# A change to a kernel

A Trainium2 kernel in Tile. Each change is traced through the code before it is run; then its result is given, and at the end why.

## The inputs

From the reference program:

~~~python
D_MODEL = 1024
BATCH = 1
SEQ = 1024
DEPTH = 2
GRID_W = 64
CTX_LEN = 256
EPS = 1e-6
F_GROUPS = 4
F_GROUP_DIM = D_MODEL // 16
F_WIDTH = F_GROUPS * F_GROUP_DIM
M_HEADS = 4
M_HEAD_DIM = 3 * D_MODEL // 32
M_WIDTH = M_HEADS * M_HEAD_DIM
M_CHUNK = 64
K_CONV = 5
A_HEADS = 4
A_NOPE = 64
A_ROPE = 32
A_V = 3 * D_MODEL // 32
A_WIDTH = A_HEADS * A_V
Q_LORA = D_MODEL // 4
KV_LORA = D_MODEL // 8
Q_BLOCK = 128
ROPE_THETA = 10000.0
MLP_HIDDEN = 4 * D_MODEL
IN_WIDTHS = (F_WIDTH, M_WIDTH, M_WIDTH, M_WIDTH, M_WIDTH, 4 * M_HEADS, Q_LORA, KV_LORA, A_ROPE)
IN_WIDTH = F_WIDTH + 4 * M_WIDTH + 4 * M_HEADS + Q_LORA + KV_LORA + A_ROPE
MIX_WIDTH = F_WIDTH + M_WIDTH + A_WIDTH
kernel_name = "hybrid_fourier_mlstm_mla_dit_block"
_drawn_inputs = setup_inputs
def setup_inputs(seed: int = 0) -> dict:
    key = jax.random.key(seed)
    ks = jax.random.split(key, 24)
    nrm = lambda k, shape, s: jax.random.normal(k, shape, jnp.float32) * s
    gain = lambda k, shape: 1.0 + 0.02 * jax.random.normal(k, shape, jnp.float32)
    f_bias = jnp.linspace(3.0, 6.0, M_HEADS, dtype=jnp.float32)
    z = jnp.zeros((M_HEADS,), jnp.float32)
    gate_base = jnp.concatenate([z, f_bias, z, f_bias])
    return {
        "x": nrm(ks[0], (BATCH, SEQ, D_MODEL), 1.0),
        "c": nrm(ks[1], (BATCH, D_MODEL), 1.0),
        "ctx": nrm(ks[2], (BATCH, CTX_LEN, D_MODEL), 1.0),
        "c_ctx": nrm(ks[3], (D_MODEL,), 1.0),
        "w_mod": nrm(ks[4], (DEPTH, D_MODEL, 6 * D_MODEL), 0.5 * D_MODEL ** -0.5),
        "b_mod": nrm(ks[5], (DEPTH, 6 * D_MODEL), 0.01),
        "g_norm1": gain(ks[6], (DEPTH, D_MODEL)),
        "g_norm2": gain(ks[7], (DEPTH, D_MODEL)),
        "w_in": nrm(ks[8], (DEPTH, D_MODEL, IN_WIDTH), D_MODEL ** -0.5),
        "b_gates": gate_base[None, :] + nrm(ks[9], (DEPTH, 4 * M_HEADS), 0.1),
        "conv_qk": nrm(ks[10], (DEPTH, K_CONV, 2 * M_WIDTH), K_CONV ** -0.5),
        "g_mlstm": gain(ks[11], (DEPTH, M_WIDTH)),
        "g_q_norm": gain(ks[12], (DEPTH, Q_LORA)),
        "g_kv_norm": gain(ks[13], (DEPTH, KV_LORA)),
        "w_uq": nrm(ks[14], (DEPTH, Q_LORA, A_HEADS * (A_NOPE + A_ROPE)), Q_LORA ** -0.5),
        "w_ukv": nrm(ks[15], (DEPTH, KV_LORA, A_HEADS * (A_NOPE + A_V)), KV_LORA ** -0.5),
        "w_out": nrm(ks[16], (DEPTH, MIX_WIDTH, D_MODEL), MIX_WIDTH ** -0.5),
        "w_up": nrm(ks[17], (DEPTH, D_MODEL, MLP_HIDDEN), D_MODEL ** -0.5),
        "w_down": nrm(ks[18], (DEPTH, MLP_HIDDEN, D_MODEL), MLP_HIDDEN ** -0.5),
        "g_final": gain(ks[19], (D_MODEL,)),
    }
def setup_inputs(seed=0):
    import zlib
    import numpy as np
    out = dict(_drawn_inputs(seed))
    spreads = {}
    factors = {'ctx': 3.681,
     'g_norm1': 8.0,
     'g_norm2': 4.488,
     'g_mlstm': 8.0,
     'g_q_norm': 8.0,
     'g_kv_norm': 8.0,
     'g_final': 2.858}
    for name, (base, spread) in spreads.items():
        noise = np.random.default_rng([zlib.crc32(name.encode()), seed]).standard_normal(out[name].shape)
        drawn = base * np.exp(spread * noise) if base else spread * noise
        out[name] = __import__('jax').numpy.asarray(drawn.astype(out[name].dtype))
    for name, factor in factors.items():
        out[name] = (out[name] * factor).astype(out[name].dtype)
    return out
~~~

## The kernel

This version passes the check below. Parts that the changes do not touch are left out, as marked.

~~~python
from contextlib import ExitStack
import concourse.bass as bass
import concourse.tile as tile
from concourse import mybir
F32 = mybir.dt.float32
F32R = mybir.dt.float32r
I32 = mybir.dt.int32
AF = mybir.ActivationFunctionType
ALU = mybir.AluOpType
AX = mybir.AxisListType
PSUM = bass.MemoryType.PSUM
D = 1024
NL = 1024
NCX = 256
NT = NL + NCX
EPS = 1e-6
HID = 4096
BLK = [(0, 512, 0), (512, 512, 0), (1024, 256, 1)]
V_C, V_BM, V_G1, V_G2, V_GF, V_CV, V_GM, V_GQ, V_GK, V_BG = 0, 16, 112, 128, 144, 152, 212, 218, 222, 224
NV = 226
C_ID, C_CC, C_SS, C_MK, C_AR, C_RP, C_AC = 0, 128, 256, 384, 640, 1152, 2176
NCST = 2178
BIG = 1e30
RM = (0.5, 0.8)
GR = (2, 0, 2, 2, 2, 1)
RF = 0.18
LT = (3,)
PK0 = (1, 2, 4, 5, 7)
PK1 = (4, 5, 6)
PO = (7, 4, 0, 1, 5, 2, 3, 6)
UA = "GGV"
UL = "GGV"
FA = "V"
LF = "GV"
DA = "GVVV"
DL = "GV"
RQ = "MAAV"
NQ = (3, 8)
GU = 7
SE = ((1, 1), (1, 0))
GL = 100
TQ = 1
LNE = (0, 1)
GN = (2, 2, 2, 2)
GPT = ('VPVP',) * 4
UA0 = (0, 1)
PB = ((1, 4, 2), (2, 3, 2))
PTL = ("VG", "VGG")
TB = 2
O2 = 1
WO = ((), ("p",))
XQ = (0, 1)
KR = ((1, 0), (1, 0))
PSO = "gtm"
AQ = (6, 6, 1, 1)
RL = 5
KO = (2, 3, 4, 5, 6, 7, 0, 1)
XJ = (4, 6)
ML = (1, 1, 1, 1, 0, 1, 0, 1)
def build(tc, A, out, dbg=None):
    nc = tc.nc
    uid = [0]
    def nm(s):
        uid[0] += 1
        return f"{s}_{uid[0]}"
    seen, alias = {}, {}
    def T(pool, shape, dt=F32, tag=None, **kw):
        if tag in alias:
            tag, kw = alias[tag], {}
            if isinstance(tag, tuple):
                pool, tag = tag
        assert kw == seen.setdefault((id(pool), tag), kw) or not kw, tag
        kw = seen[(id(pool), tag)]
        return pool.tile(list(shape), dt, tag=tag, name=nm(tag), **kw)
    keep = []
    class Pools:
        def __init__(self):
            self.l = []
        def __call__(self, name, bufs=1, side="left", space=None):
            kw = dict(name=nm(name), bufs=bufs, reuse_waits="tile")
            if space is not None:
                kw["space"] = space
            else:
                kw["side"] = side
            cm = tc.tile_pool(**kw)
            p = cm.__enter__()
            keep.append(p)
            self.l.append(cm)
            return p
        def close(self):
            for cm in reversed(self.l):
                cm.__exit__(None, None, None)
            self.l = []
    V, S, G, PE = nc.vector, nc.scalar, nc.gpsimd, nc.tensor
    def f32(ap):
        return ap.bitcast(F32)
    dram = Pools()
    dp = dram("dram", space=bass.MemoryType.DRAM)
    def DT(name, shape):
        return T(dp, shape, F32, tag=name)
    cpool = Pools()
    cst = cpool("const")
    ident = T(cst, [128, 128], tag="cst")
    nc.sync.dma_start(ident, A["cst"][:, :128])
    vec = T(cst, [128, NV], tag="vec")
    nc.sync.dma_start(vec, A["vec"])
    ones = T(cst, [128, 128], tag="ones")
    V.memset(ones, 1.0)
    modT = [T(cst, [128, 2, 48], tag=f"mod{l}") for l in range(2)]
    Gm = [[T(cst, [128, 2, 8], tag=f"G{l}{i}") for i in range(2)] for l in range(2)]
# ... lines 111 to 114 left out
    def mm3(ps, lh, ll, rh, rl, first, last, rlast=0):
        PE.matmul(ps, lh, rh, start=first, stop=False)
        if rlast:
            PE.matmul(ps, ll, rh, start=False, stop=False)
            PE.matmul(ps, lh, rl, start=False, stop=last)
            return
        PE.matmul(ps, lh, rl, start=False, stop=False)
        PE.matmul(ps, ll, rh, start=False, stop=last)
    def split(dst, src, hi=None, lo=None):
        (hi or S).activation(dst[0], src, AF.Copy) if (hi is None or hi is S) else hi.tensor_copy(dst[0], src)
        (lo or G).tensor_tensor(dst[1], src, f32(dst[0]), ALU.subtract)
    ring = None
    hk = {}
    def behind(*names):
        st = ExitStack()
        for n in names:
            if n is not None:
                st.enter_context(tc.issue_after(hk[n].ins))
        return st
    NRING = 10
    wcnt = [0, 9]
    def wunit(src, f=None):
        f = T(ring, [128, 512], tag="wf", bufs=3) if f is None else f
        nc.sync.dma_start(f, src)
        r = T(ring, [128, 2, 512], F32R, tag="wr", bufs=NRING)
        wcnt[0] += 1
        split((r[:, 0], r[:, 1]), f, lo=V if wcnt[0] < wcnt[1] and wcnt[0] % 2 else G)
        return r
# ... lines 143 to 157 left out
    def rstd_bcast(ss, n, width, pool, psp, tag, eng=None):
# ... lines 159 to 161 left out
        for t in range(nt):
            hk["sum"] = PE.matmul(pa[:, t:t + 1], ss[:, t * 128:(t + 1) * 128], ones[:, 0:1], start=True, stop=True)
        v = T(pool, [128, 4], tag="rb_v")
        V.tensor_scalar(v[:, :nt], pa[:, :nt], 1.0 / width, EPS, ALU.mult, ALU.add)
        y = T(pool, [128, 4], tag="rb_y")
        rstd_small(y[:, :nt], v[:, :nt], nt, pool, eng=eng)
        pb = pt if n <= 256 else T(psp, [128, 512], tag=tag)
        for t in range(nt):
            hk["R"] = PE.matmul(pb[:, t * 128:(t + 1) * 128], y[:, t:t + 1].to_broadcast([128, 128]), ident, start=True, stop=True)
        return pb
    xs = [DT(f"xs{b}", [128, 8, BLK[b][1]]) for b in range(3)]
    dq = DT("dq", [384, NT])
# ... lines 174 to 186 left out
    def gemv_v(l, tiles, psp, tag, pool, wt):
        ga = T(cst, [128, 2, 48], tag="ga")
        for kh in range(2):
            cb = []
            for w in range(2):
                pc = T(psp, [128, 512], tag=tag)
                for t in range(4):
                    PE.matmul(pc[:, t * 128:(t + 1) * 128], cf[:, 4 * kh + t, w:w + 1].to_broadcast([128, 128]), ident, start=True, stop=True)
                cb.append(pc)
                yield
            for j in tiles:
                f = T(wt[0], [128, 512], tag=wt[1])
                nc.sync.dma_start(f, A["w_mt"][l, j, :, 512 * kh:512 * kh + 512])
                for w in range(2):
                    junk = T(cst, [128, 512], mybir.dt.bfloat16, tag="junk")
                    V.scalar_tensor_tensor(junk, f, 1.0, cb[w], ALU.mult, ALU.mult, accum_out=(ga, modT[l])[kh][:, w, j:j + 1])
                yield
        a, n = tiles[0], len(tiles)
        r = slice(a, a + n)
        m = modT[l][:, :, r]
        V.tensor_tensor(m, m, ga[:, :, r], ALU.add)
        V.tensor_tensor(m, m, vec[:, V_BM + 48 * l + a:V_BM + 48 * l + a + n].unsqueeze(1).to_broadcast([128, 2, n]), ALU.add)
        for i in range(2):
            if 8 + 24 * i in tiles:
                make_G(l, i)
        yield
    def pull(g, n):
        for _ in range(n):
            try:
                next(g)
            except StopIteration:
                return False
        return True
    def make_G(l, i, a=0, b=8):
        for w in range(2):
            sc = modT[l][:, w, 8 + 24 * i + a:8 + 24 * i + b]
            V.scalar_tensor_tensor(Gm[l][i][:, w, a:b], sc, 1.0, vec[:, (V_G1, V_G2)[i] + 8 * l + a:(V_G1, V_G2)[i] + 8 * l + b],
                                   ALU.add, ALU.mult)
    def accum_ss(ss, x, j, pool, n, eng=None):
        if j == 0:
            S.activation(ss[:, :n], x, AF.Square)
        else:
            sq = T(pool, [128, 512], tag="sq")
            S.activation(sq[:, :n], x, AF.Square)
            (eng or G).tensor_tensor(ss[:, :n], ss[:, :n], sq[:, :n], ALU.add)
    def modulate(l, i, b, xt, ss, h, pool, psp, tag):
        n, w = BLK[b][1], BLK[b][2]
        R = rstd_bcast(ss, n, D, pool, psp, tag)
# ... lines 235 to 245 left out
    def open_ring(sd):
        nonlocal ring
        ring = Pools()
        rp = ring("ring", side=sd)
        closer, ring = ring, rp
        return closer
    def open_big(sd, b):
        p = Pools()
        big[b] = p("big", side=sd)
        return p
    def h_tile(b):
        return T(big[b], [128, 2, 8, BLK[b][1]], F32R, tag=f"A{b}")
# ... lines 258 to 261 left out
    def open_ip(sd):
        p = Pools()
        e = p("ev", side=sd)
        w = p("wk", side=sd)
        seen[(id(e), "ev")] = dict(bufs=2)
        seen[(id(w), "gt")] = dict(bufs=2)
        alias["gst"] = alias["vo"] = alias["ev"] = (e, "ev")
        return p, w
# ... lines 270 to 279 left out
    def in_psum(order_="mtg"):
        p = Pools()
        q = {c: p("ps" + c, bufs=4 if c == "m" else 2, space=PSUM) for c in order_}
        return p, q["m"], q["t"], q["g"]
# ... lines 284 to 290 left out
    def load_x(b):
        t0, n, _ = BLK[b]
        if b:
            S.copy(xT[b][:, :, 0:1], modT[0][:, 0, XJ[b - 1]:XJ[b - 1] + 1].unsqueeze(1).to_broadcast([128, 8, 1]))
        for q in range(4):
            nc.sync.dma_start(xT[b][:, 2 * q:2 * q + 2], A["x"][:, 2 * q:2 * q + 2, t0:t0 + n])
# ... lines 297 to 307 left out
        if b == 0:
            R = rstd_bcast(ss[b], n, D, wk, pst, "t", eng=G)
# ... lines 310 to 313 left out
    def unit(l, u, own=None):
        return [wunit(A["w_in"][l, u, :, 2 * q:2 * q + 2, :].rearrange("p k m -> p (k m)"),
                      own[q // 2][:, q % 2] if isinstance(own, list) else xT[1][:, own + q] if own is not None else None).rearrange("p l (k m) -> p l k m", k=2) for q in range(4)]
    def mod0(b, ks):
        n, w = BLK[b][1], BLK[b][2]
        for k in ks:
            x, h = xT[b][:, k], hT[b]
            V.tensor_scalar(x, x, Gm[0][0][:, w, k:k + 1], modT[0][:, w, k:k + 1], ALU.mult, ALU.add)
            split((h[:, 0, k], h[:, 1, k]), x, lo=(G, V)[ML[k]])
# ... lines 323 to 325 left out
    def bcast_c():
        for w in range(2):
            for kh in range(2):
                pc = T(psm, [128, 512], tag="mm")
                for t in range(4):
                    PE.matmul(pc[:, t * 128:(t + 1) * 128], cf[:, 4 * kh + t, w:w + 1].to_broadcast([128, 128]), ident, start=True, stop=True)
                S.copy(cb[:, w, 512 * kh:512 * kh + 512], pc)
    gbuf = T(big[1], [128, 8, 1024], tag="A1")
    gcnt = [0]
    def gemv0(js, low, pat):
        pm = T(psg, [128, 512], tag="gv")
        for i, j in enumerate(js):
            f = gbuf[:, gcnt[0] % 8]
            gcnt[0] += 1
            if pat[i] == "P":
                nc.sync.dma_start(f, A["w_md"][j])
                with tc.high_priority(offset=-low):
                    for k in range(8):
                        PE.matmul(pm[:, 2 * j:2 * j + 2], f[:, k * 128:(k + 1) * 128], cf[:, k], start=k == 0, stop=k == 7)
                m = modT[0][:, :, j]
                V.tensor_tensor(m, pm[:, 2 * j:2 * j + 2], vec[:, V_BM + j:V_BM + j + 1].to_broadcast([128, 2]), ALU.add)
            else:
                nc.sync.dma_start(f, A["w_mt"][0, j])
# ... lines 349 to 372 left out
    for l in range(2):
# ... lines 374 to 384 left out
        def bpull(n):
            with tc.high_priority(offset=0):
                pull(gv, n)
        def fm(r, i, b):
            bpull(rate)
            n = BLK[b][1]
            ps = T(psm, [128, 512], tag="mm")
            sl = slice(i * 128, (i + 1) * 128)
            for k in range(8):
                w_ = r[k // 2]
                mm3(ps[:, :n], w_[:, 0, k % 2, sl], w_[:, 1, k % 2, sl], hT[b][:, 0, k, :], hT[b][:, 1, k, :], k == 0, k == 7, RL & 2)
            return ps
# ... lines 397 to 401 left out
        def fetch():
            if todo:
                ahead.append(unit(l, todo.pop(0)))
        def unit_(pre=True):
            if pre:
                fetch()
            return ahead.pop(0)
        nlow = 0
        def lownorm(r, tiles, b, g, dst):
# ... lines 411 to 423 left out
            R = rstd_bcast(s2, n, 128 * len(tiles), wk, pst, "t", eng=LNE[l] and G)
# ... lines 425 to 500 left out
        V.tensor_scalar(lf, ab, 2.0, None, ALU.add)
        V.reciprocal(lf, lf)
        V.tensor_tensor(ab, ab, lf, ALU.mult)
        zz = T(gp, [104, 128], tag="zz")
# ... lines 505 to 553 left out
        for d in range(2):
            nc.sync.dma_start(mc[64 * d:64 * d + 40, 0:1], dmb[40 * d:40 * d + 40])
            nc.sync.dma_start(mc[64 * d:64 * d + 40, 1:2], dnu[40 * d:40 * d + 40])
        nc.sync.dma_start(decb, ddc.to_broadcast([96, 80]))
        V.tensor_scalar(cm, cm, mc[:, 0:1], None, ALU.max)
        nc.sync.dma_start(dM, cm)
# ... lines 560 to 574 left out
        for n_, ti in enumerate((4, 5, 2, 3, 0, 1)):
            rate = GR[2 + n_ // 2]
            if ti % 2 == 0:
                r = unit_()
                if ti == 0:
                    ps = T(pst, [128, 512], tag="t")
                    for q, src in enumerate((a_, wkr, cm)):
                        PE.transpose(ps[:, 104 * q:104 * q + 104], src, ident[:104, :104])
                    for q, dst in enumerate((aT, wkT, flT)):
                        S.copy(dst, ps[:, 104 * q:104 * q + 104])
# ... lines 585 to 610 left out
        for b in ((0, 2, 1) if ctx_all else (2, 0, 1)):
            v_tiles(r, 1, b)
            p0 = tc.cur_priority
            if b < 2 or ctx_all:
                v_tiles(r1, 2, b)
        pull(gv, 1000)
        gpp.close()
        cv.close()
# ... lines 619 to 629 left out
        kp = mx("kp", side=side)
        atp = mx("at", side=side)
        f0 = mx("f0", side=side)
        psS = mx("psS", bufs=PB[l][0], space=PSUM)
        psV = mx("psV", bufs=1, space=PSUM)
        psM = mx("psM", bufs=PB[l][1], space=PSUM)
        lq = Pools()
        psL = lq("psL", bufs=PB[l][2], space=PSUM)
        def tok(ci):
            return slice(ci * 128, (ci + 1) * 128)
        def fourier(fo):
# ... lines 641 to 648 left out
            CC, SS = cc[:, 0], cc[:, 1]
            for i in range(2):
# ... lines 651 to 653 left out
                yt = T(fo, [128, NT], tag="yt")
                yield
                for (o, N, scl) in ((0, NL, 1.0), (NL, NCX, 2.0))[:2 if ctx_all else 1]:
                    lat = N == NL
                    H = N // 2
# ... lines 659 to 676 left out
                    else:
                        fl = [up, um]
                        sp_ = up[:, H:H + 1]
                    yield
                    ucs = []
                    for src, M in zip(fl, (CC, SS)):
                        ps = T(psL, [128, 512], tag="l")
                        for j in range(H // 128):
                            PE.matmul(ps[:, j * 128:(j + 1) * 128], src[:, j * 128:(j + 1) * 128], M, start=True, stop=True)
                        uc = T(fo, [128, 2, 512], F32R, tag="uc", bufs=2)
                        split((uc[:, 0, :H], uc[:, 1, :H]), ps[:, :H], lo=V)
                        ucs.append(uc)
                    uh = T(fo, [1, 2, 128], F32R, tag="uh")
                    ps = T(psL, [128, 512], tag="l")
                    PE.matmul(ps[0:1, 0:128], sp_, CC, start=True, stop=True)
                    split((uh[:, 0], uh[:, 1]), ps[0:1, :128], lo=V)
                    yield
                    pp = []
                    for q in range(2):
                        pa = T(psL, [128, 512], tag="l")
                        for e in ((1, 0) if lat else (0,)):
# ... lines 698 to 705 left out
                            if special:
                                nr = 256 if lat else H
                                PE.matmul(pa[:, cols], uh[:, 0], ar[:, :nr], start=False, stop=False)
                                PE.matmul(pa[:, cols], uh[:, 1], ar[:, :nr], start=False, stop=True)
                        pp.append(pa)
                    pa, pb = pp
                    bs = T(fo, [128, 512], tag="bs")
                    S.activation(bs[:, :H], pb[:, :H], AF.Copy, scale=scl)
                    fw = yt[:, o:o + H]
                    bw = yt[:, o + H + 1:o + N][:, ::-1]
                    if lat:
                        v2 = lambda a: a.rearrange("p (e r) -> p e r", e=2)
                        V.scalar_tensor_tensor(fw.rearrange("p (r e) -> p e r", e=2), v2(pa), scl, v2(bs), ALU.mult, ALU.subtract)
                        V.scalar_tensor_tensor(bw[:, 0::2], pa[:, 256:512], scl, bs[:, 256:512], ALU.mult, ALU.add)
                        V.scalar_tensor_tensor(bw[:, 1::2], pa[:, 1:256], scl, bs[:, 1:256], ALU.mult, ALU.add)
                    else:
                        V.scalar_tensor_tensor(fw, pa[:, :H], scl, bs[:, :H], ALU.mult, ALU.subtract)
                        V.scalar_tensor_tensor(bw, pa[:, 1:H], scl, bs[:, 1:H], ALU.mult, ALU.add)
                    pc = T(psL, [128, 512], tag="l")
                    nt = 2 if lat else 1
                    for j in range(nt):
                        for hl in range(2):
                            PE.matmul(pc[:, 0:2], ucs[0][:, hl, j * 128:(j + 1) * 128], acol, start=(j + hl == 0), stop=False)
                    for hl in range(2):
                        PE.matmul(pc[:, 0:2], uh[:, hl], acol[0:1, :], start=False, stop=hl == 1)
                    S.activation(yt[:, o + H:o + H + 1], pc[:, 0:1], AF.Copy, scale=scl)
                    yield
                nc.sync.dma_start(dy[sl, :nn], yt[:, :nn])
        def mlstm(mlp_):
            msk = T(mlp_, [128, 2, 128], tag="msk")
            nc.sync.dma_start(msk, A["cst"][:, C_MK:C_MK + 256].rearrange("p (d t) -> p d t", d=2))
            def load_v(ci):
                vc = T(mlp_, [128, 4, 97], tag="vc", bufs=2)
                G.memset(vc[:, :, 96:97], 1.0)
                nc.sync.dma_start(vc[:, :, 0:96], dv[tok(ci), 0:384].rearrange("t (h e) -> t h e", h=4))
                return vc
# ... lines 742 to 744 left out
            for p in range(9):
                for d in range(2):
# ... lines 747 to 751 left out
                    for h in range(4):
                        PE.transpose(ps[:, h * 96:(h + 1) * 96], kc[:, h, :], ident[:96, :96])
                    kt = T(mlp_, [128, 512], tag="tm", bufs=2)
                    S.copy(kt[:, :384], ps[:, :384])
                    wcol = wkT[:, 64 * d + ci:64 * d + ci + 31:10]
                    wv = T(mlp_, [128, 4, 128], tag="Mb", bufs=2)
                    G.tensor_tensor(wv[:, :, :97], vc, wcol.unsqueeze(2).to_broadcast([128, 4, 97]), ALU.mult)
                    pc = T(psL, [128, 512], tag="l")
                    for h in range(4):
                        PE.matmul(pc[:96, h * 97:(h + 1) * 97], kt[:, h * 96:(h + 1) * 96], wv[:, h, :97], start=True, stop=True)
                    C = T(mlp_, [96, 4, 128], tag=("qw", "Wb")[d], bufs=2)
                    pv = pc[:96, :388].rearrange("p (h e) -> p h e", h=4)
                    if p == 0:
                        S.copy(C[:, :, :97], pv)
# ... lines 766 to 770 left out
                    nc.sync.dma_start(dC[d, ci].rearrange("p (h e) -> p h e", h=4), C[:, :, :97])
                    yield
            def tail(ci, hs, mo):
                hsum = hs[0]
# ... lines 775 to 780 left out
                rstd_small(y4, v4, 4, mlp_)
                V.tensor_tensor(hsum, hsum, y4.unsqueeze(2).to_broadcast([128, 4, 96]), ALU.mult)
                hf = hsum.rearrange("p h e -> p (h e)")
                V.scalar_tensor_tensor(mo, mo, 1.0, hf, ALU.add, ALU.mult)
                pt = T(psL, [128, 512], tag="l")
                for i in range(3):
                    PE.transpose(pt[:, i * 128:(i + 1) * 128], mo[:, i * 128:(i + 1) * 128], ident)
                ym = T(mlp_, [128, 3, 128], tag="ym", bufs=2)
                for i in range(3):
# ... lines 790 to 792 left out
            for ci in range(10 if ctx_all else 8):
# ... lines 794 to 801 left out
                for h in range(4):
                    PE.matmul(sp[:, h * 128:(h + 1) * 128], kc[:, h, :], qc[:, h, :], start=True, stop=True)
                ssb = T(mlp_, [128, 512], tag="ssb")
                S.copy(ssb, sp)
                yield
                hs = []
                for d in range(2):
                    Mb = T(mlp_, [128, 4, 128], tag="Mb", bufs=2)
                    Wb = T(mlp_, [96, 4, 128], tag="Wb", bufs=2)
                    for src, dst, np_ in ((dM, Mb, 128), (dW, Wb, 96)):
                        v_ = src[64 * d:64 * d + 40].rearrange("(h c) t -> h c t", h=4)[:, ci, :]
                        nc.sync.dma_start(dst, v_.unsqueeze(0).to_broadcast([np_, 4, 128]))
                    tm = T(mlp_, [128, 4, 128], tag="tm", bufs=2)
                    G.tensor_tensor(tm, msk[:, d].unsqueeze(1).to_broadcast([128, 4, 128]), Mb, ALU.subtract)
                    for h in range(4):
                        col = 64 * d + 10 * h + ci
# ... lines 818 to 820 left out
                    if not first:
                        pi = order[d][order[d].index(ci) - 1]
                        qw = T(mlp_, [96, 4, 128], tag="qw", bufs=2)
                        G.tensor_tensor(qw, qc, Wb, ALU.mult)
                        Cp = T(mlp_, [96, 4, 97], tag="Cp", bufs=2)
                        nc.sync.dma_start(Cp, dC[d, pi].rearrange("p (h e) -> p h e", h=4))
                    po = T(psL, [128, 512], tag="l")
                    for h in range(4):
                        o = po[:, h * 97:(h + 1) * 97]
                        PE.matmul(o, tm[:, h], vc[:, h], start=True, stop=first)
                        if not first:
                            PE.matmul(o, qw[:, h], Cp[:, h], start=False, stop=True)
                    pv = po[:, :388].rearrange("p (h e) -> p h e", h=4)
                    dn = T(mlp_, [128, 4], tag="dn", bufs=2)
                    fl = flT[:, 64 * d + ci:64 * d + ci + 31:10]
                    V.scalar_tensor_tensor(dn, pv[:, :, 96], -1.0, fl, ALU.mult, ALU.max)
                    V.tensor_tensor(dn, pv[:, :, 96], dn, ALU.max)
                    V.reciprocal(dn, dn)
                    hd = T(mlp_, [128, 4, 96], tag=f"hd{d}", bufs=2)
                    V.tensor_tensor(hd, pv[:, :, 0:96], dn.unsqueeze(2).to_broadcast([128, 4, 96]), ALU.mult)
                    hs.append(hd)
                    yield
                    if d == 1 and pend is not None:
                        tail(*pend)
                        yield
                pend = (ci, hs, mo)
            tail(*pend)
            yield
        scale = 96.0 ** -0.5
        rope = T(kp, [128, NL], tag="rope")
        nc.sync.dma_start(rope[64:128], A["cst"][64:128, C_RP:C_RP + NL])
        KT = [T(xp0, [128, 4096], F32R, tag="x0")[:97, :2 * NT].rearrange("p (l t) -> p l t", l=2), T(kp, [97, 2, NT], F32R, tag="KT")]
        Vt = [T(atp, [128, 2, 2, 2, 97], F32R, tag=f"Vt{i}") for i in range(5)]
        Qs, Pr = {}, {}
        def k_rope():
            for i in range(2):
                G.memset(f32(KT[i][96:97, 0]), -1.0)
                G.memset(f32(KT[i][96:97, 1]), 0.0)
            for i in range(5):
                G.memset(f32(Vt[i][:, 0, :, :, 96:97]), 1.0)
                G.memset(f32(Vt[i][:, 1, :, :, 96:97]), 0.0)
            for b in range(3):
                t0, n, w = BLK[b]
                tt = slice(t0, t0 + n)
                kr = krw[64:96, tt]
                if w == 0:
                    kr = T(kp, [96, 512], tag="qf")[64:96, :n]
                    t1 = T(kp, [96, 512], tag="q1")
                    V.tensor_tensor(kr, krw[64:96, tt], rope[64:96, tt], ALU.mult)
                    V.tensor_tensor(t1[64:96, :n], krw[96:128, tt], rope[96:128, tt], ALU.mult)
                    V.tensor_tensor(kr, kr, t1[64:96, :n], ALU.add)
                for i in range(2):
                    split((KT[i][64:96, 0, tt], KT[i][64:96, 1, tt]), kr, lo=(G, V)[KR[l][(2 * b + i) % len(KR[l])]])
        def v_piece(hp, t2):
            ps = T(psM, [128, 512], tag="m")
            cols = slice(256 + 192 * hp, 256 + 192 * hp + 192)
            for i in range(2):
                t = tok(2 * t2 + i)
                mm3(ps[:, 192 * i:192 * i + 192], ckn[:, 0, t], ckn[:, 1, t], wkv[:, 0, cols], wkv[:, 1, cols], True, True)
            v = Vt[t2].rearrange("p l t h e -> p l (t h) e")
            split((v[:, 0, :, 0:96], v[:, 1, :, 0:96]), ps[:, :384].rearrange("p (a e) -> p a e", e=96), lo=V)
        def k_piece(h, b):
            t0, n, w = BLK[b]
            tt = slice(t0, t0 + n)
            ps = T(psM, [128, 512], tag="m")
            cols = slice(64 * h, 64 * h + 64)
            mm3(ps[:64, :n], wkv[:, 0, cols], wkv[:, 1, cols], ckn[:, 0, tt], ckn[:, 1, tt], True, True, RL & 8)
            K = KT[h % 2]
            split((K[0:64, 0, tt], K[0:64, 1, tt]), ps[:64, :n], lo=V)
        def q_piece(h, b):
            t0, n, w = BLK[b]
            tt = slice(t0, t0 + n)
            Q = T(kp, [97, 2, 512], F32R, tag="Q", bufs=3)
            ps = T(psM, [128, 512], tag="m")
            for k in range(2):
                cols = slice(512 * k + 128 * h, 512 * k + 128 * h + 128)
                mm3(ps[:, :n], wq[:, 0, cols], wq[:, 1, cols], cqn[:, 0, k, tt], cqn[:, 1, k, tt], k == 0, k == 1, RL & 8)
            qf = T(kp, [96, 512], tag="qf")
            if w == 0:
                S.copy(qf[:64, :n], ps[:64, :n])
                q1 = T(kp, [96, 512], tag="q1")
                V.tensor_tensor(qf[64:96, :n], ps[64:96, :n], rope[64:96, tt], ALU.mult)
                V.tensor_tensor(q1[64:96, :n], ps[96:128, :n], rope[96:128, tt], ALU.mult)
                V.tensor_tensor(qf[64:96, :n], qf[64:96, :n], q1[64:96, :n], ALU.add)
            else:
                S.copy(qf[:, :n], ps[:96, :n])
            split((Q[:96, 0, :n], Q[:96, 1, :n]), qf[:, :n], lo=G)
            Qs[h, b] = Q
        def max_piece(h, qb, qs, i):
            Q, K = Qs[h, qb], KT[h % 2]
            if (h, qb) not in Pr:
                Pr[h, qb] = T(atp, [128, 4, 4], tag="mx", bufs=2)
            t0, n, _ = BLK[i]
            ps = T(psM, [128, 512], tag="m")
            PE.matmul(ps[:, :n], Q[:96, 0, qs * 128:qs * 128 + 128], K[:96, 0, t0:t0 + n], start=True, stop=True)
            V.tensor_reduce(Pr[h, qb][:, qs, i:i + 1], ps[:, :n], AX.X, ALU.max)
        def max_row(h, qb, kbs):
            Q, nq = Qs[h, qb], BLK[qb][1]
            nt = nq // 128
            m1 = T(atp, [128, 4], tag="m1", bufs=2)
            V.tensor_reduce(m1[:, :nt], Pr[h, qb][:, :nt, kbs[0]:kbs[-1] + 1], AX.X, ALU.max)
            pr = T(psM, [128, 512], tag="m")
            for t in range(nt):
                PE.transpose(pr[0:1, t * 128:(t + 1) * 128], m1[:, t:t + 1], ident)
            split((Q[96:97, 0, :nq], Q[96:97, 1, :nq]), pr[0:1, :nq], lo=V)
        def prepare(h, qb):
            kbs = [0, 1, 2] if qb < 2 else [2]
            r = [lambda: q_piece(h, qb)]
            r += [lambda qs=qs, i=i: max_piece(h, qb, qs, i) for qs in range(BLK[qb][1] // 128) for i in kbs]
            return r + [lambda: max_row(h, qb, kbs)]
        def finish(h, qb, po):
            q0, nq, w = BLK[qb]
            tt = slice(q0, q0 + nq)
            ya = T(atp, [97, 512], tag="ya", bufs=2)
            S.copy(ya[:, :nq], po[:97, :nq])
            V.reciprocal(ya[96:97, :nq], ya[96:97, :nq])
            yield
            pb = T(psM, [128, 512], tag="m")
            PE.matmul(pb[:96, :nq], ones[96:97, :96], ya[96:97, :nq], start=True, stop=True)
            V.tensor_tensor(ya[:96, :nq], ya[:96, :nq], pb[:96, :nq], ALU.mult)
            nc.sync.dma_start(dy[640 + 96 * h:736 + 96 * h, tt], ya[:96, :nq])
        xT, ss, yT, wo = [None] * 3, [None] * 3, [None] * 3, []
        def wtile(src):
            return [wunit(src[:, 512 * q:512 * q + 512]).rearrange("p l (k m) -> p l k m", k=4) for q in range(2)]
        def x_tiles(pool, bs_):
            for b in bs_:
                xT[b] = T(pool, [128, 8, BLK[b][1]], tag=f"x{b}")
                ss[b] = T(pool, [128, BLK[b][1]], tag=f"ss{b}")
        def load_y(b):
            t0, n, w = BLK[b]
            yT[b] = h_tile(b)
            for k in KO:
                yf = T(wk, [128, 512], tag=("yf", "yf2")[k % 2])
                nc.sync.dma_start(yf[:, :n], dy[k * 128:(k + 1) * 128, t0:t0 + n])
                split((yT[b][:, 0, k], yT[b][:, 1, k]), yf[:, :n], lo=V)
        def out_tile(j, b):
            t0, n, w = BLK[b]
            r = wo[j]
            xo = T(wk, [128, 512], tag="xo", bufs=2)
            nc.sync.dma_start(xo[:, :n], xs[b][:, j] if l else A["x"][:, j, t0:t0 + n])
            ps = T(psm, [128, 512], tag="mm")
            for k in KO:
                mm3(ps[:, :n], r[k // 4][:, 0, k % 4], r[k // 4][:, 1, k % 4], yT[b][:, 0, k], yT[b][:, 1, k], k == KO[0], k == KO[-1], RL & 4)
            V.scalar_tensor_tensor(xT[b][:, j], ps[:, :n], modT[l][:, w, 16 + j:17 + j], xo[:, :n], ALU.mult, ALU.add)
            accum_ss(ss[b], xT[b][:, j], j, wk, n)
            (nc.sync, nc.scalar)[XQ[l] if b == 0 else 0].dma_start(xs[b][:, j], xT[b][:, j])
        mlq = Pools()
        gm_ = mlstm(mlq("ml", side=other))
        bg = [k_rope] + [lambda b=b: k_piece(0, b) for b in (2, 0, 1)] + prepare(0, 0) + [lambda t=t: v_piece(0, t) for t in range(5)]
        p1 = tc.cur_priority - p0
        for f_ in bg:
            with tc.high_priority(offset=p1):
                pull(gm_, 1)
                f_()
        fq = None
        steps = [10 if qb < 2 else 2 for _, qb in blocks]
        tot = sum(steps[:-1])
        def side_work():
            nonlocal fq, mlq
            if mlq is not None:
                quota["m"] += quota["rm"]
                while quota["m"] >= 1:
                    quota["m"] -= 1
                    if not pull(gm_, 1):
                        mlq.close()
                        mlq = None
                        fq = Pools()
                        quota["g"] = fourier(fq("fo", side=other))
                        break
            elif quota["g"] is not None:
                quota["f"] += quota["rf"]
                while quota["f"] >= 1:
                    quota["f"] -= 1
                    if not pull(quota["g"], 1):
                        quota["g"] = None
                        break
        nm_ = 18 + 4 * (10 if ctx_all else 8) - len(bg) + 1
        nf_ = (7 if ctx_all else 4) * 2 + 1
        quota = dict(m=0.0, f=0.0, g=None, rm=nm_ / (tot * RM[l]), rf=nf_ / (tot * RF))
        ending = None
        for bi, (h, qb) in enumerate(blocks):
            q0, nq, w = BLK[qb]
            kts = list(range(10)) if w == 0 else [8, 9]
            bg = []
            if qb == 0:
                for b in border[1:]:
                    bg += prepare(h, b)
            elif qb == 1 and h < 3:
                bg = [lambda b=b: k_piece(h + 1, b) for b in range(3)] + prepare(h + 1, 0)
            lastb = bi == len(blocks) - 1
            if lastb:
                while mlq is not None or quota["g"] is not None:
                    side_work()
                fq.close()
                lq.close()
                ap_.close()
                rings = [open_big(other, 0), open_ring(other)] + [open_big(other, b) for b in border[1:-1]]
                alias.update(yf=(kp, "q1"), yf2=(kp, "qf"), xo=(kp, "Q"), sq=(kp, "rope"))
                wk = atp
                pm0 = Pools()
                psm = pm0("psm0", bufs=2, space=PSUM)
                x_tiles(xp0, (0,))
            Q, K = Qs[h, qb], KT[h % 2]
            po = T(psV, [128, 512], tag="v")
            if ending is not None:
                bg.insert(0, lambda e=ending: pull(e, 2))
            nbg = len(bg)
            for i, kt in enumerate(kts):
                ps = T(psS, [128, 512], tag="s")
                mm3(ps[:, :nq], K[:, 0, tok(kt)], K[:, 1, tok(kt)], Q[:, 0, :nq], Q[:, 1, :nq], True, True)
                pf = T(atp, [128, 512], tag="P", bufs=3)
                S.activation(pf[:, :nq], ps[:, :nq], AF.Exp, scale=scale)
                PT = T(atp, [128, 2, 512], F32R, tag="PT", bufs=5)
                split((PT[:, 0, :nq], PT[:, 1, :nq]), pf[:, :nq], lo=G if PTL[l][kt % len(PTL[l])] == "G" else V)
                v = Vt[kt // 2]
                mm3(po[:97, :nq], v[:, 0, kt % 2, h % 2], v[:, 1, kt % 2, h % 2], PT[:, 0, :nq], PT[:, 1, :nq], i == 0, i == len(kts) - 1, RL & 1)
                if h == 1 and qb == 1 and kt % 2:
                    v_piece(1, kt // 2)
                while bg and len(bg) > nbg * (len(kts) - 1 - i) / len(kts):
                    bg.pop(0)()
                if not lastb:
                    side_work()
                elif i == 0:
                    wo.append(wtile(A["w_out"][l, 0]))
                    for b in border[:-1]:
                        load_y(b)
                elif i in (1, 3, 5, 7):
                    wo.append(wtile(A["w_out"][l, len(wo)]))
                    if i in LT:
                        out_tile(LT.index(i), 0)
            ending = finish(h, qb, po)
            pull(ending, 1)
        pull(ending, 2)
        for j in range(len(LT), 5):
            out_tile(j, 0)
        pm0.close()
        alias.clear()
        mx.close()
        rings.append(open_big(other, 1))
        xpp = Pools()
        xp = xpp("x12", side=side)
        x_tiles(xp, (1, 2)[:nb - 1])
        xpool = (xp0, xp, xp)
        mp = Pools()
        wk = mp("wk", side=side)
        for t_, n_ in (("c", 4 if ctx_all else 5), ("r2", 2), ("p", 3 if ctx_all else 9)):
            seen[(id(wk), t_)] = dict(bufs=n_)
        for t_ in WO[l]:
            T(wk, [128, 1024] if t_ == "r2" else [128, 512] if t_ == "p" else [128, 2, 512], tag=t_)
        alias.update(xo="r2", yf="c", yf2="c", sq="p")
        psm = mp("psm", bufs=6, space=PSUM)
        pst = mp("pst", bufs=2, space=PSUM)
        def lo_(pat, c=[0]):
            c[0] += 1
            return G if pat[c[0] % len(pat)] == "G" else V
        def raw(l_, i_, b, h=None, R=None):
            n, w = BLK[b][1:]
            R = rstd_bcast(ss[b], n, D, wk, pst, "t") if R is None else R
            for k in (0, 4, 1, 5, 2, 6, 3, 7):
                x = xT[b][:, k]
                hk["raw"] = V.scalar_tensor_tensor(x, x, Gm[l_][i_][:, w, k:k + 1], R[:, :n], ALU.mult, ALU.mult)
                sh = modT[l_][:, w, 24 * i_ + k:24 * i_ + k + 1]
                S.activation(x, x, AF.Identity, bias=sh)
                if h is not None:
                    split((h[:, 0, k], h[:, 1, k]), x, lo=lo_(LF))
                yield k
        def form(b):
            h = h_tile(b)
            for k in raw(l, 1, b):
                split((h[:, 0, k], h[:, 1, k]), xT[b][:, k], lo=lo_(LF))
            return h
        for b in border[1:]:
            if b == 1:
                load_y(b)
            for j in range(5):
                out_tile(j, b)
        for j in range(5, 8):
            wo.append(wtile(A["w_out"][l, j]))
        hf = {}
        for b in border:
            for j in range(5, 8):
                out_tile(j, b)
            if b != 1:
                hf[b] = form(b)
        NPR = HID // 256
        da = DT(f"da{l}", [4, NPR, 128, 512])
        dac = DT(f"dac{l}", [NPR, 128, 512])
        dp1 = DT(f"dp1{l}", [NPR, 128, 512])
        H = {"A11": [(hf[0][:, 0, k], hf[0][:, 1, k]) for k in range(4)], "A12": [(hf[0][:, 0, k], hf[0][:, 1, k]) for k in range(4, 8)]}
        cslot, rslot, nslot = [None], [None], [0, 0]
        def ctile():
            i = nslot[0] = (nslot[0] + 1) % len(cslot)
            return T(wk, [128, 2, 512], F32R, tag="c") if cslot[i] is None else cslot[i]
        def rtile():
            i = nslot[1] = (nslot[1] + 1) % len(rslot)
            return T(wk, [128, 1024], tag="r2") if rslot[i] is None else rslot[i]
        def csplit(src, pat, c=None):
            c = ctile() if c is None else c
            split((c[:, 0], c[:, 1]), src, lo=lo_(pat))
            return c
        def prod(ps, c, h, first, last, n=512):
            for k in range(4):
                sl = slice(128 * k, 128 * k + 128)
                mm3(ps, c[:, 0, sl], c[:, 1, sl], h[k][0][:, :n], h[k][1][:, :n], first and k == 0, last and k == 3)
        def relu2(dst, src, mode):
            if mode == "A":
                S.activation(dst, src, AF.Relu)
                S.activation(dst, dst, AF.Square)
            elif mode == "V":
                V.scalar_tensor_tensor(dst, src, 0.0, src, ALU.max, ALU.mult)
            else:
                S.activation(dst, src, AF.Relu)
                V.scalar_tensor_tensor(dst, src, 0.0, dst, ALU.max, ALU.mult)
        def P_(tag="p"):
            return T(*((wk, [128, 512]) if tag == "p" else (ring, [128, 512])), tag=tag)
        p1s = {}
        def mmt():
            return T(psm, [128, 512], tag="mm")
        def up_pair(p, a, b):
            add = lambda *x: lo_(UA).tensor_tensor(*x)
            ra = rtile()
            nc.sync.dma_start(ra, A["w_up"][l, 2 * p])
            cxa = a and ctx_all
            if b or cxa:
                rb = rtile()
                nc.sync.dma_start(rb, A["w_up"][l, 2 * p + 1])
                B12, B22 = rb[:, :512], rb[:, 512:]
            B11, B21 = ra[:, :512], ra[:, 512:]
            cx = [(hf[2][:, 0, k], hf[2][:, 1, k]) for k in range(8)] if cxa else None
            def out_(x, blk, mode):
                relu2(x, x, mode)
                nc.sync.dma_start(da[blk, p], x)
            def pr_(c, h):
                ps = mmt()
                prod(ps, c, H[h], True, True)
                return ps
            if a:
                c11 = csplit(B11, UL)
                ps = pr_(c11, "A11")
                p1s[p] = P_()
                S.copy(p1s[p], ps)
                if not b and ctx_all:
                    nc.sync.dma_start(dp1[p], p1s[p])
                if cxa:
                    psc = mmt()
                    prod(psc[:, :256], c11, cx[:4], True, False, 256)
                c21 = csplit(B21, UL)
                ps = pr_(c21, "A12")
# ... lines 1169 to 1171 left out
                if cxa:
                    prod(psc[:, :256], c21, cx[4:], False, True, 256)
                    c12 = csplit(B12, UL)
            if b and not a and ctx_all:
# ... lines 1176 to 1202 left out
            if cxa:
                prod(psc[:, 256:], c12, cx[:4], True, False, 256)
                prod(psc[:, 256:], c22, cx[4:], False, True, 256)
                xc = P_("wf")
                relu2(xc, psc, "M")
                nc.sync.dma_start(dac[p], xc)
        Q = NQ[l]
        up_pair(0, True, False)
        h2 = h_tile(1)
        sw = [T(ring, [128, 2, 512], F32R, tag="wr") for _ in range(10)]
        s4 = T(xp, [128, 2, 2, 512], F32R, tag="x2") if ctx_all else T(wk, [128, 2, 2, 512], F32R, tag="s4")
        sw += [s4[:, 0], s4[:, 1]]
        pr = lambda t: (t[:, 0], t[:, 1])
        H["S2"] = [(h2[:, 0, k], h2[:, 1, k]) for k in range(4)]
        H["A22"] = [(h2[:, 0, k], h2[:, 1, k]) for k in range(4, 8)]
        H["S3"], H["S1"], H["S4"] = ([pr(t) for t in sw[i:i + 4]] for i in (0, 4, 8))
        nq_ = 1
        for k in raw(l, 1, 1):
# ... lines 1221 to 1223 left out
            r11, r12, r21, r22 = xT[0][:, i], xT[0][:, k], xT[1][:, i], xT[1][:, k]
            add = lambda *x: lo_(FA).tensor_tensor(*x)
            split(H["A22"][i], r22, lo=lo_(LF))
            add(r22, r21, r22, ALU.add)
# ... lines 1228 to 1233 left out
            split(H["S4"][i], r12, lo=lo_(LF))
            while nq_ < 1 + (Q - 1) * (i + 1) / 4 and nq_ < Q:
                up_pair(nq_, True, False)
                nq_ += 1
        x0c = T(xp0, [128, 4, 2, 512], F32R, tag="x0")
# ... lines 1239 to 1242 left out
        def later():
            yield from gemv_v(1, range(48), pst, "t", wk, (ring, "wf"))
        gv = later() if l == 0 else iter(())
        for p in range(NPR):
            up_pair(p, p >= Q, True)
            pull(gv, GU)
        pull(gv, 1000)
        T4K = [128, 2, 512]
        A0t = T(big[0], [128, 4, 4, 512], tag="A0")
# ... lines 1252 to 1255 left out
        BL = [[r2t[0], r2t[1]]] + [[A0t[:, i, 0:2], A0t[:, i, 2:4]] for i in range(4)] + [[wrt[2 * i], wrt[2 * i + 1]] for i in range(5)]
# ... lines 1257 to 1270 left out
        def cAt(src):
            nc_[0] += 1
            return csplit(src, DL, cA[nc_[0] % len(cA)])
        def cBt(src):
            nc_[1] += 1
            return csplit(src, DL, cB[nc_[1] % len(cB)])
# ... lines 1277 to 1280 left out
        def gains(b, j):
            return modT[l][:, BLK[b][2], 40 + j:41 + j]
        def put(b, j, src, sq=None, eng=None):
            xj = xT[b][:, j]
            V.scalar_tensor_tensor(xj, src, gains(b, j), xj, ALU.mult, ALU.add)
            if sq is not None:
                if nss[b] == 0:
                    S.activation(ss[b], xj, AF.Square)
                else:
                    S.activation(sq, xj, AF.Square)
                    (eng or G).tensor_tensor(ss[b], ss[b], sq, ALU.add)
                nss[b] += 1
        wdn = A["w_dn"][l].rearrange("(p h) q t -> p h q t", h=2)
        NCH = NPR // 4
# ... lines 1295 to 1304 left out
        def load(c, n_):
            for i in range(2):
                ps_ = slice(4 * c + 2 * i, 4 * c + 2 * i + 2)
                if n_[0] == "A":
                    src = da[{"A11": 0, "A12": 1, "A21": 2, "A22": 3}[n_], ps_]
                else:
                    src = wdn[ps_, int(n_[1]) - 1, :, 512 * (int(n_[2]) - 1):512 * int(n_[2])]
                nc.sync.dma_start(where[n_][i], src.rearrange("p q t -> q p t"))
        def comb(d, x, op, y):
            for i in range(2):
                lo_(DA).tensor_tensor(where[d][i], where[x][i], where[y][i], op)
        def run(ps, an, bn, after=None, frm=1):
            for k in range(4):
                a_ = cAt(blk[an][k])
                b_ = cBt(blk[bn][k])
                for j in range(4):
                    sl = slice(128 * j, 128 * j + 128)
                    with behind(after if 4 * k + j >= frm else None):
                        mm3(ps[j], b_[:, 0, sl], b_[:, 1, sl], a_[:, 0], a_[:, 1], k == 0, k == 3)
# ... lines 1324 to 1337 left out
        def finish_(b, lastc):
# ... lines 1339 to 1347 left out
            R = rstd_bcast(ss[b], n, D, wk, pst, "t")
# ... lines 1349 to 1359 left out
        for c in range(NCH):
# ... lines 1361 to 1371 left out
            for o_ in ["P1x", "P2y", "P6x", "P7y", "P5x", "P4y", "P3x"] if not ctx_all and c < O2 else orders[lastc]:
# ... lines 1373 to 1448 left out
                elif o_ == "P4" and last and lastc:
# ... lines 1450 to 1472 left out
                    for th in range(2):
                        tl = slice(256 * th, 256 * th + 256)
                        R = Rh[th]
# ... lines 1476 to 1495 left out
                elif o_ == "e1" and not last:
                    nc.sync.dma_start(xs[1], xT[1])
                    late.append(lambda: [0 for k in raw(1, 0, 1, h=hT[1], R=R1[0])])
                else:
                    if o_ == "e0" and not last:
# ... lines 1501 to 1516 left out
def host_arrays(inputs):
# ... lines 1518 to 1520 left out
    A = {"x": np.ascontiguousarray(np.concatenate([g["x"][0], g["ctx"][0]]).reshape(NT, 8, 128).transpose(2, 1, 0))}
    A["w_md"] = np.ascontiguousarray(g["w_mod"][0, :, :2048].reshape(8, 128, 16, 128).transpose(2, 1, 0, 3)).reshape(16, 128, 1024)
    A["w_mt"] = np.ascontiguousarray(g["w_mod"].transpose(0, 2, 1)).reshape(2, 48, 128, 1024)
    kr = np.arange(2192, 2224)
    partner = lambda i: i.reshape(2, 2, 8)[:, ::-1].reshape(-1)
    R = lambda a, b: np.arange(a, b)
    cols = [np.concatenate([R(1792, 1808), np.resize(R(1792, 1808), 48), kr, partner(kr), R(2064, 2192)]), R(1808, 2064)]
# ... lines 1528 to 1541 left out
    v = np.zeros((128, NV), f)
    col = lambda a: np.asarray(a).reshape(-1, 128).T
    v[:, V_C:V_C + 8] = col(g["c"][0])
    v[:, V_C + 8:V_C + 16] = col(g["c_ctx"])
# ... lines 1546 to 1574 left out
    n = np.arange(256)
    an = lambda k: 2 * np.pi * ((n[:, None] * k[None]) % 1024) / 1024
    t = np.stack([fn(an(2 * n + e)) for fn in (np.cos, np.sin) for e in range(2)]).astype(f) / f(256)
    t[3, 0] = (1 - 2 * (n % 2)) / 256.0
# ... lines 1579 to 1582 left out
def make(A, dbg=None):
    import concourse.bacc as _bacc
    nc = _bacc.Bacc("TRN2", target_bir_lowering=False, num_devices=1)
    aps = {}
    for name, a in A.items():
        aps[name] = nc.dram_tensor(f"in_{name}", a.shape, mybir.dt.from_np(a.dtype), kind="ExternalInput").ap()
    o = nc.dram_tensor("out_0", (128, 8, 1024), F32, kind="ExternalOutput").ap()
    with tile.TileContext(nc, schedule_with_timeline_sim=True) as tc:
        build(tc, aps, o, dbg)
    return nc
def kernel(**inputs):
    from concourse.bass_utils import run_bass_kernel_spmd
    A = host_arrays(inputs)
    nc = make(A)
    r = run_bass_kernel_spmd(nc, [{f"in_{k}": v for k, v in A.items()}], core_ids=[0])
    import numpy as np
    return np.ascontiguousarray(r.results[0]["out_0"].transpose(2, 1, 0)).reshape(1, 1024, 1024)
~~~

## The check

Each version is built for the chip and then run in the instruction-level simulator with its race detector on. The run must end, and the outputs must be finite and agree with the reference within bounds. A version can fail by a data race, a semaphore race, a deadlock, NaN or inf, wrong values, a read of memory that it has not written, or a refusal by the build. The simulator fills memory that was never written with NaN and refuses most reads of bytes that still belong to an earlier tile. Tile gives a tile its slot at its first write; tiles of one tag take their slots in the order in which the code first writes them, while other ready work may be reordered; a deadlock over slots is found when the kernel is built.

## Change 1, to the kernel above

~~~diff
--- before.py
+++ after.py
@@ -933,10 +933,17 @@
             tt = slice(q0, q0 + nq)
             ya = T(atp, [97, 512], tag="ya", bufs=2)
             S.copy(ya[:, :nq], po[:97, :nq])
-            V.reciprocal(ya[96:97, :nq], ya[96:97, :nq])
+            yield
+            nqt = nq // 128
+            pc = T(psM, [128, 512], tag="m")
+            for t in range(nqt):
+                PE.matmul(pc[:, t:t + 1], ya[96:97, t * 128:t * 128 + 128], ones[96:97, 0:1], start=True, stop=True)
+            rc = T(atp, [128, 4], tag="rc", bufs=2)
+            V.reciprocal(rc[:, :nqt], pc[:, :nqt])
             yield
             pb = T(psM, [128, 512], tag="m")
-            PE.matmul(pb[:96, :nq], ones[96:97, :96], ya[96:97, :nq], start=True, stop=True)
+            for t in range(nqt):
+                PE.matmul(pb[:96, t * 128:t * 128 + 128], rc[:, t:t + 1].to_broadcast([128, 96]), ident, start=True, stop=True)
             V.tensor_tensor(ya[:96, :nq], ya[:96, :nq], pb[:96, :nq], ALU.mult)
             nc.sync.dma_start(dy[640 + 96 * h:736 + 96 * h, tt], ya[:96, :nq])
         xT, ss, yT, wo = [None] * 3, [None] * 3, [None] * 3, []
@@ -1023,7 +1030,7 @@
             Q, K = Qs[h, qb], KT[h % 2]
             po = T(psV, [128, 512], tag="v")
             if ending is not None:
-                bg.insert(0, lambda e=ending: pull(e, 2))
+                bg[0:0] = [lambda e=ending: pull(e, 1), lambda e=ending: pull(e, 1)]
             nbg = len(bg)
             for i, kt in enumerate(kts):
                 ps = T(psS, [128, 512], tag="s")
@@ -1050,7 +1057,7 @@
                         out_tile(LT.index(i), 0)
             ending = finish(h, qb, po)
             pull(ending, 1)
-        pull(ending, 2)
+        pull(ending, 3)
         for j in range(len(LT), 5):
             out_tile(j, 0)
         pm0.close()
~~~

### Trace

**Step 1. The hunks, in order.**
- Hunk 1, `finish`: the SBUF reciprocal on `ya[96:97]` goes. In its place come a `yield`, a PSUM tile `pc` (pool `psM`, tag "m"), one K=1 matmul per 128 queries, an SBUF tile `rc` (pool `atp`, tag "rc", [128, 4], bufs=2) and a reciprocal from PSUM into it. The broadcast matmul becomes `nqt` matmuls of `rc` against `ident` into `pb`.
- Hunk 2, block loop: one background entry `pull(e, 2)` becomes two entries `pull(e, 1)`.
- Hunk 3, after the loop: `pull(ending, 2)` becomes `pull(ending, 3)`.

**Step 2. Is the new arithmetic right?** With nq = 512, nqt = 4. At t = 0 the stationary operand is `ya[96:97, 0:128]` (K=1, M=128) and the moving one is `ones[96:97, 0:1]`, so `pc[m, 0] = ya[96, m]`. At t = 3 the source is columns 384 to 511 and column 3 is written. For the context block nq = 256 and nqt = 2. `rc[:, :nqt]` is fully written before it is read.

The second group has `rc[:, t:t + 1]` broadcast to [128, 96] as stationary and `ident` as moving. So `pb[m, 128t + n]` is the sum over k of `rc[k, t] * ident[k, n]`, which equals `rc[n, t]`. That is the reciprocal of the denominator of query 128t + n, in all 96 rows. The algebra is the old result.

**Step 3. Do the repeated `start=True` matmuls destroy earlier columns?** Four groups go to one bank. The Trainium skill's PSUM page says that a first matmul clears the written-bits of the bank, not the data, and unwritten bytes keep their values. Each column range here is a single finished group, so nothing later accumulates on it. This closes.

**Step 4. Operand legality.** Both K=1 operands start at partition 96, and `ones` is [128, 128] and filled by `V.memset(ones, 1.0)`. `V.reciprocal(rc[:, :nqt], pc[:, :nqt])` has one PSUM input and an fp32 SBUF output, which VectorE may do. The final multiply has `ya` in SBUF and `pb` in PSUM, hence only one PSUM input. `ya[96:97]` is written by `S.copy(ya[:, :nq], po[:97, :nq])` before PE reads it.

**Step 5. Slots.** `psM` has 4 banks in layer 0 and 3 in layer 1. `pc` is drained by the reciprocal and `pb` by the multiply; neither needs a later "m" tile to be freed. `ya` has two slots, and the ending of block bi is issued during block bi+1, before that block makes its own `ya`. `rc` has two slots of 16 bytes of payload per partition, so growth is small. No cycle of slots appears.

**Step 6. Does the generator always finish?** After `pull(ending, 1)` the copy is issued and the generator stands at its first `yield`. The first entry issues `pc`, the matmuls and the reciprocal, and stops at the second `yield`. The second entry issues `pb`, the multiply and the DMA, then meets StopIteration. At the last trip `i = len(kts) - 1` the bound in the `while` is 0, so every entry is popped. The final `pull(ending, 3)` is also enough. Completion is assured; the moment of it is a separate question.

**Step 7. When is the DMA to `dy` issued now?** The loop is `while bg and len(bg) > nbg * (len(kts) - 1 - i) / len(kts)`. A block whose own background list is empty is the sensitive case.

The last block: `border[:-1]` is loaded early, while block 1 gets `open_big(other, 1)` and `load_y(b)` only after the loop, so `border` ends in 1. The branch `elif qb == 1 and h < 3` prepares `(h + 1, 0)`, so qb = 1 closes each head and the last block is (3, 1). The lines building `blocks` are left out, but these lines fix that much. For (3, 1), w = 0, so `kts` has 10 entries. Neither branch fills `bg`: qb is not 0, and h is not below 3.

Before the change: nbg = 1. At i = 0, 1 > 0.9, so the single entry pops and the whole ending is issued, DMA included.

After the change: nbg = 2. At i = 0 the bound is 2·9/10 = 1.8. 2 > 1.8 pops the first entry; then 1 > 1.8 is false. At i = 1 the bound is 1.6, at i = 4 it is 1.0 and 1 > 1.0 is false; at i = 5 it is 0.8 and the second entry pops. So the multiply and `nc.sync.dma_start(dy[640 + 96 * h:736 + 96 * h, tt], ...)` are issued at i = 5.

**Step 8. Is anything reading those rows between i = 0 and i = 5?** After the `while`, at i = 0 of the last block, the code runs `for b in border[:-1]: load_y(b)`. `load_y` reads `dy[k * 128:(k + 1) * 128, t0:t0 + n]` for all eight k.

The pending ending belongs to the block before (3, 1), a head-3 block whose qb lies in `border[:-1]`: qb = 2 where the context is processed, otherwise qb = 0. Its rows are 640 + 288 = 928 to 1023, wholly inside k = 7. For qb = 2 its columns are 1024 to 1279, exactly what `load_y(2)` loads.

**Step 9. Can Tile's dependencies rescue the order?** Dependencies are traced from program order. The read is traced first and the write second, so the edge makes the write wait for the read. Tile preserves the wrong order on every schedule; there is no race, but the reader cannot get the new rows.

**Step 10. What do the bytes hold?** In layer 0 the printed writer of rows 928 to 1023 is the `finish` of head 3, and its DMA for the penultimate block has not been issued. `fourier` and `mlstm` produce the other parts of the mix width: 256 + 384 = 640 rows precede attention. So `load_y` reads a region of `dy` nobody has written yet. The simulator's fill there is NaN. In layer 1, where qb = 0 would be the pending block, the same read would find layer 0's stale rows, if `dy` is one tensor; that comes later.

**Step 11. Remaining place.** `pull(ending, 3)` for (3, 1) comes before `load_y(1)`, so block 1 is loaded after its write. This closes.

**Step 12. Forecast.** The arithmetic, operands and slots hold. The split of the ending moves the `dy` write of the penultimate block from i = 0 to i = 5, behind the `load_y` that consumes it, on every schedule. The first failure expected is a read of never-written `dy` rows in layer 0.

Verdict before the run: it reads memory that it has not written, or goes out of bounds (chance of passing: 4 in 100).

### Result

The version produced NaN or inf.

~~~text
NonfiniteError: dy_29_91 has 24576 nan elements, 75%
~~~

## Trying a fix

Steps 7 to 10 found this fault. In `dy_29_91`, 24576 elements are 96 rows times 256 columns, and 75% makes the read 128 by 256: `load_y(2)` at k = 7, missing rows 928 to 1023. The last block must finish the pending ending before `load_y`.

~~~diff
--- before.py
+++ after.py
@@ -1031,5 +1031,5 @@
             po = T(psV, [128, 512], tag="v")
             if ending is not None:
-                bg[0:0] = [lambda e=ending: pull(e, 1), lambda e=ending: pull(e, 1)]
+                bg[0:0] = [lambda e=ending: pull(e, 2)] if lastb else [lambda e=ending: pull(e, 1), lambda e=ending: pull(e, 1)]
             nbg = len(bg)
             for i, kt in enumerate(kts):
~~~

In block (3, 1) `nbg` is 1 again, so 1 > 0.9 pops the entry at i = 0, and `pull(e, 2)` issues both remaining parts, DMA included, before `load_y`. Tile then makes the read wait for the write. Other blocks keep the split and always drain their lists. `pc` and `pb` are taken in turn from `psM`, with no extra slots. What remains is a numerical fault that the NaN stop hid, which the traced algebra makes unlikely. Chance of passing: 93 in 100.

The patched version passed the check.

The run confirms that issuing the whole ending at i = 0 of the last block removes the NaN, and that no second fault was hidden; the patched version was not run on a chip. The patch cures the fault: the write is again traced before `load_y`. It gives up the split in the last block only, where both remaining parts are issued in one entry. The printed lines show no other place to mend.

## Why change 1 failed

The rule comes from the code and from Tile's program-order dependencies: a read traced before a write cannot wait for it. Before the change, the single `pull(e, 2)` entry popped at i = 0, before the loads, and protected them. A chip would be harmed too: it would load whatever bytes lay in `dy` and use them in `out_tile`. On a chip this is not run.

The trace in hindsight. The forecast had the cause and the place right; its verdict named a read of unwritten memory, while the check reported the same fault as NaN in `dy`. Steps 7 and 8 decided it, and they hold.

Step 8's choice of qb = 2 as the penultimate block in layer 0 rested on left-out lines (`blocks`, `border`), as did step 10's view of who else writes `dy`. The size of the NaN region bears both out.

The layer 1 case of step 10, stale rows of layer 0 under qb = 0, was not reached by the failing run. The patched version finishes the pending ending before `load_y` in both layers, so it does not have it.

To carry over. When a deferred piece of work is split into more queue entries, rerun the queue's pop test for every block whose code reads the result, whether or not its queue is otherwise empty, and check that the final write is still issued before that read.
